# A change to a kernel

A Trainium2 kernel in Tile for eight cores. Each change is traced through the code before it is run; then its result is given, and at the end why.

## The inputs

From the reference program:

~~~python
D_MODEL = 1024
BATCH = 1
SEQ = 256
DEPTH = 1
GRID_W = 64
CTX_LEN = 256
HEAD_DIM = 64
D_MIX = D_MODEL
NA_HEADS = (D_MIX // 2) // HEAD_DIM
NA_WIDTH = NA_HEADS * HEAD_DIM
NA_WIN_R = 8
NA_WIN_C = 16
DIFF_QK = HEAD_DIM
DIFF_V = 2 * DIFF_QK
DIFF_HEADS = (D_MIX - NA_WIDTH) // DIFF_V
DIFF_WIDTH = DIFF_HEADS * DIFF_V
DIFF_QK_WIDTH = 2 * DIFF_HEADS * DIFF_QK
QKV_WIDTH = 3 * NA_WIDTH + 2 * DIFF_QK_WIDTH + DIFF_WIDTH
Q_BLOCK = 128
ROPE_THETA = 10000.0
PEER_HEADS = 8
PEER_NKEYS = 128
PEER_EXPERTS = PEER_NKEYS * PEER_NKEYS
PEER_QDIM = 256
PEER_TOPK = 16
TOKEN_BLOCK = 128
N_MOD = 6
EPS = 1e-6
kernel_name = "hybrid_natten_diffattn_peer_block"
_drawn_inputs = setup_float32
def setup_float32(seed: int = 0) -> dict:
    key = jax.random.key(0)
    ks = jax.random.split(key, 16)
    nrm = lambda k, shape, s: s * jax.random.normal(k, shape, jnp.float32)
    return {
        "x": nrm(ks[0], (BATCH, SEQ, D_MODEL), 1.0),
        "c": nrm(ks[1], (BATCH, D_MODEL), 1.0),
        "ctx": nrm(ks[2], (BATCH, CTX_LEN, D_MODEL), 1.0),
        "c_ctx": nrm(ks[3], (D_MODEL,), 1.0),
        "w_ada": nrm(ks[4], (DEPTH, D_MODEL, N_MOD * D_MODEL), 0.5 * D_MODEL ** -0.5),
        "b_ada": nrm(ks[5], (DEPTH, N_MOD * D_MODEL), 0.02),
        "g_norm": 1.0 + nrm(ks[6], (DEPTH, 4, D_MODEL), 0.02),
        "w_in": nrm(ks[7], (DEPTH, D_MODEL, QKV_WIDTH), D_MODEL ** -0.5),
        "na_rel_bias": nrm(ks[8], (DEPTH, NA_HEADS, 2 * NA_WIN_R - 1, 2 * NA_WIN_C - 1), 0.1),
        "diff_lambda": nrm(ks[9], (DEPTH, 4, DIFF_QK), 0.1),
        "diff_subln": 1.0 + nrm(ks[10], (DEPTH, DIFF_V), 0.02),
        "w_out": nrm(ks[11], (DEPTH, D_MIX, D_MODEL), D_MIX ** -0.5),
        "peer_wq": nrm(ks[12], (DEPTH, D_MODEL, PEER_HEADS * PEER_QDIM), D_MODEL ** -0.5),
        "peer_keys": nrm(ks[13], (DEPTH, PEER_HEADS, 2, PEER_NKEYS, PEER_QDIM // 2), (PEER_QDIM // 2) ** -0.5),
        "peer_u": nrm(ks[14], (DEPTH, PEER_EXPERTS, D_MODEL), D_MODEL ** -0.5),
        "peer_v": nrm(ks[15], (DEPTH, PEER_EXPERTS, D_MODEL), D_MODEL ** -0.5),
    }
def setup_float32(seed=0):
    import zlib
    import numpy as np
    out = dict(_drawn_inputs(seed))
    spreads = {}
    factors = {'na_rel_bias': 3.813, 'diff_lambda': 2.72}
    for name, (base, spread) in spreads.items():
        noise = np.random.default_rng([zlib.crc32(name.encode()), seed]).standard_normal(out[name].shape)
        drawn = base * np.exp(spread * noise) if base else spread * noise
        out[name] = __import__('jax').numpy.asarray(drawn.astype(out[name].dtype))
    for name, factor in factors.items():
        out[name] = (out[name] * factor).astype(out[name].dtype)
    return out
def setup_inputs():
    return {k: jnp.asarray(v).astype(jnp.bfloat16) for k, v in setup_float32(0).items()}
~~~

## The kernel

This version passes the check below.

~~~python
import numpy as np
import concourse.bass as bass
from concourse import mybir
A8 = ("core_a", "core_b", "hbm")
BF = mybir.dt.bfloat16
F32 = mybir.dt.float32
U32 = mybir.dt.uint32
ACTF = mybir.ActivationFunctionType
OP = mybir.AluOpType
AX = mybir.AxisListType.X
EPS = 1e-6
def input_shard_spec():
    return {
        "na_rel_bias": (None, ("core_a", "core_b"), None, None),
        "peer_wq": (None, None, A8),
        "peer_keys": (None, A8, None, None, None),
        "peer_u": (None, A8, None),
        "peer_v": (None, A8, None),
    }
def _bf16_const():
    ident = np.eye(128, dtype=np.float32)
    swap = np.zeros((128, 128), np.float32)
    for i in range(128):
        swap[i ^ 1, i] = 1.0
    iota = np.tile(np.arange(128, dtype=np.float32), (128, 1))
    w = np.arange(128) % 64
    c = np.arange(256) % 64
    cs = np.clip(w - 8, 0, 48)
    ok = (c[None] >= cs[:, None]) & (c[None] < cs[:, None] + 16)
    mask = np.where(ok, 0.0, -1e30).astype(np.float32)
    rev = np.zeros((128, 128), np.float32)
    for i in range(128):
        rev[i ^ 63, i] = 1.0
    mask = rev.T @ mask
    return np.concatenate([ident, swap, iota, mask, rev], axis=1)
def _rope_const():
    inv = (10000.0 ** (-np.arange(16, dtype=np.float32) / 16)).astype(np.float32)
    t = np.arange(256)
    ang = np.concatenate([(t // 64)[:, None] * inv, (t % 64)[:, None] * inv], -1)
    cos, sin = np.cos(ang), np.sin(ang)
    f = (np.arange(128) % 64) // 2
    sgn = np.where(np.arange(128) % 2 == 0, -1.0, 1.0)
    C = cos[:, f].T
    S = sin[:, f].T * sgn[:, None]
    rows = []
    for hf in range(2):
        o = np.concatenate([t[hf * 128:hf * 128 + 128], t[(1 - hf) * 128:(1 - hf) * 128 + 128]])
        rows.append(np.concatenate([C[:, o], S[:, o]], axis=1))
    return np.concatenate(rows, axis=0).astype(np.float32)
def kernel(tc, ins, outs):
    nc = tc.nc
    out = outs[0]
    G8 = [list(range(8))]
    V, S, P, T = nc.vector, nc.scalar, nc.gpsimd, nc.tensor
    import ml_dtypes
    cst = nc.inline_tensor(_bf16_const().astype(ml_dtypes.bfloat16), name="cst_bf")
    rope = nc.inline_tensor(_rope_const(), name="cst_rope")
    ioc = nc.inline_tensor(np.concatenate([np.arange(128), np.arange(128), np.arange(256)]).astype(np.uint32)[None], name="cst_iota")
    NOSYNC = mybir.DependencyInfo(mybir.DependencyClass.NoSync, mybir.DependencyReason.DATA)
    with tc.sbuf_pool(name="cp", bufs=1) as cp, tc.sbuf_pool(name="wk", bufs=2) as wk, \
            tc.psum_pool(name="ps", bufs=1) as pp:
        def pt(shape, dt, tag, bufs, name=None):
            return pp.tile(shape, dt, tag=tag, bufs=bufs, name=name or tag)
        def tp_tile(shape, dt=BF):
            return pt(shape, dt, "tp", 2)
        def mm_tile(shape):
            return pt(shape, F32, "mm", 4)
        def acc_tile(shape):
            return pt(shape, F32, "acc", 2)
        SYNC = mybir.DependencyInfo(mybir.DependencyClass.Sync, mybir.DependencyReason.SCHED_ONLY)
        gate = [None]
        def open_gate(src, eng=None):
            t = cp.tile([1, 1], F32, name="gate", bufs=4)
            gate[0] = (eng or P).tensor_copy(t[:], src)
        def load(dst, src):
            d = nc.sync.dma_start(out=dst, in_=src)
            if gate[0] is not None:
                tc.add_manual_dep(d.ins, gate[0].ins.name, SYNC, reason="paced load")
            return d
        epc = tc.sbuf_pool(name="ep", bufs=1)
        ep = epc.__enter__()
        cb = cp.tile([128, 768], BF, name="cb")
        ident, swap, iota, mask = cb[:, 0:128], cb[:, 128:256], cb[:, 256:384], cb[:, 384:640]
        rev = cb[:, 640:768]
        vr = cp.tile([97, 128], BF, name="vr")
        xt = ep.tile([128, 4, 1024], BF, name="xt")
        x = ins["x"][0]
        S.dma_start(out=cb[:, 0:128], in_=cst[:, 0:128])
        S.dma_start(out=vr[0:8], in_=ins["c"][0].rearrange("(k p) -> k p", p=128))
        S.dma_start(out=vr[8:16], in_=ins["c_ctx"][:].rearrange("(k p) -> k p", p=128))
        S.preload_act_table_set("natural_log_exp_and_others")
        PW = 160
        tdr = nc.dram_tensor("bias_pad", [2 * 15 * PW + 64], BF)
        tds = ep.tile([30, PW], BF, name="tds")
        V.memset(tds[:], 0.0)
        P.dma_start(out=tds[:, 64:95], in_=ins["na_rel_bias"][0].rearrange("h r c -> (h r) c"))
        P.dma_start(out=tdr[0:30 * PW].rearrange("(r c) -> r c", c=PW), in_=tds[:])
        pid = nc.sync.partition_id()
        grp, hf = pid // 2, pid % 2
        wa = ep.tile([128, 8, 256], BF, name="wa")
        wada = ins["w_ada"][0].rearrange("(k p) n -> p k n", p=128)
        nc.sync.dma_start(out=xt[:, 2:4], in_=ins["ctx"][0].rearrange("(a p) d -> p a d", p=128))
        nc.sync.dma_start(out=wa[:], in_=wada[:, :, bass.ds(pid * 256, 256)])
        nc.sync.dma_start(out=xt[:, 0], in_=x[bass.ds(hf * 128, 128), :])
        nc.sync.dma_start(out=xt[:, 1], in_=x[bass.ds(128 - hf * 128, 128), :])
        nc.sync.dma_start(out=vr[16:48], in_=ins["g_norm"][0].rearrange("n (k p) -> (n k) p", p=128))
        nc.sync.dma_start(out=vr[48:96], in_=ins["b_ada"][0].rearrange("(k p) -> k p", p=128))
        nc.sync.dma_start(out=vr[96:97], in_=ins["diff_subln"][:, :])
        wi = ep.tile([128, 8, 6, 128], BF, name="wi")
        win = ins["w_in"][0].rearrange("(k p) n -> p k n", p=128)
        def load_qk(col, base, ms=(0, 1)):
            for m in ms:
                load(wi[:, :, col, m * 64:m * 64 + 64], win[:, :, bass.ds(grp * 64 + (base + m * 256), 64)])
        def load_wi(col, base):
            load(wi[:, :, col], win[:, :, bass.ds(grp * 128 + base, 128)])
        load_qk(3, 2048, (0,))
        ones = cp.tile([128, 128], BF, name="ones")
        V.memset(ones[:], 1.0 / 1024)
        epst = cp.tile([128, 1], F32, name="epst")
        V.memset(epst[:], EPS)
        wz = ep.tile([128, 512], BF, name="wz")
        V.memset(wz[:], 0.0)
        wps = mm_tile([128, 512])
        for i in range(7):
            T.matmul(wps[:], lhsT=wz[:, 0:128], rhs=wz[:], start=True, stop=True)
        def rsqrt_(dst, src):
            S.activation(dst, src, ACTF.Ln, bias=epst[0:src.shape[0], :])
            return S.activation(dst, dst, ACTF.Exp, scale=-0.5)
        def collect(pieces, wait_each=False, **kw):
            with tc.collective(replica_groups=G8, shared_outs=[p[0] for p in pieces], sems=len(pieces)) as ccx:
                sems = list(ccx.sems)
                for n, (d, src, *own) in enumerate(pieces):
                    ccx.remote_dma_broadcast_einops(d, src, remote_sem=sems[n], **(own[0] if own else kw))
                    if wait_each:
                        ccx.wait_inc(sems[n], 16, acquire=[d])
                if not wait_each:
                    for n, (d, *_) in enumerate(pieces):
                        ccx.wait_inc(sems[n], 16, acquire=[d])
        AG = dict(repeat="R p f -> S p R f")
        A2A = dict(rearrange="R p S f -> S p R f")
        ssq = cp.tile([128, 4], F32, name="ssq")
        rst = cp.tile([128, 4], F32, name="rst")
        ssh = cp.tile([128, 1], F32, name="ssh")
        def sq_s(a, c, dst):
            scr = wk.tile([128, 1024], BF, name="scr", bufs=4)
            return S.activation(scr[:, c], xt[:, a, c], ACTF.Square, scale=1.0 / 32, accum_out=dst)
        def sq_v(a, c, dst):
            scr = wk.tile([128, 1024], BF, name="scr", bufs=4)
            return V.scalar_tensor_tensor(scr[:, c], in0=xt[:, a, c], scalar=1.0 / 1024, in1=xt[:, a, c], op0=OP.mult, op1=OP.mult, accum_out=dst)
        al = slice(0, 1024)
        sq_s(2, al, ssq[:, 2:3])
        sq_v(3, al, ssq[:, 3:4])
        tpc = tp_tile([128, 16])
        T.transpose(tpc[:], vr[0:16], ident[0:16, 0:16])
        sg = cp.tile([128, 16], F32, name="sg")
        S.activation(sg[:], tpc[:], ACTF.Exp, scale=-1.0)
        V.tensor_scalar_add(sg[:], sg[:], 1.0)
        V.reciprocal(sg[:], sg[:])
        V.tensor_mul(sg[:], sg[:], tpc[:])
        cc = cp.tile([128, 8, 2, 2], BF, name="cc")
        sgv = sg[:].rearrange("p (s k) -> p k s", s=2)
        V.tensor_copy(cc[:, :, :, 0], sgv)
        cclo = V.tensor_sub(cc[:, :, :, 1], sgv, cc[:, :, :, 0])
        rsqrt_(rst[:, 2:4], ssq[:, 2:4])
        keep = tp_tile([8, 512], F32)
        def warm(src, n, after=None):
            for _ in range(n):
                w = T.matmul(keep[:], lhsT=src, rhs=wz[:], start=True, stop=True)
                if after is not None:
                    tc.add_manual_dep(w.ins, after.ins.name, NOSYNC, reason="filler")
        warm(wz[:, 0:8], 6)
        def matvec(w, nblk, name):
            ps = acc_tile([128, nblk, 4])
            for b in range(nblk):
                for k in range(8):
                    T.matmul(ps[:, b], lhsT=w[:, k, b * 128:b * 128 + 128], rhs=cc[:, k].rearrange("p a b -> p (a b)"),
                             start=k == 0, stop=k == 7)
            m = cp.tile([128, nblk, 2], F32, name=name)
            return m, V.tensor_reduce(m[:], ps[:].rearrange("p b (s h) -> p b s h", h=2), axis=AX, op=OP.add)
        xn_ = ep.tile([128, 4, 1024], BF, name="xn_")
        xps = {}
        def normed(pr, after=None):
            for a in (pr, pr + 1):
                xi = V.tensor_scalar_mul(xn_[:, a], xt[:, a], rst[:, a:a + 1])
                if after is not None:
                    tc.add_manual_dep(xi.ins, after.ins.name, NOSYNC, reason="conditioning first")
            for kh in range(2):
                xps[pr, kh] = pt([128, 4, 256], BF, "mm", 4)
                for k in range(4):
                    for a in range(2):
                        o = (kh * 4 + k) * 128
                        T.transpose(xps[pr, kh][:, k, a * 128:a * 128 + 128], xn_[:, pr + a, o:o + 128], ident)
        mA, mAr = matvec(wa, 2, "mA")
        tpv = tp_tile([128, 97])
        tpvi = T.transpose(tpv[:], vr[:], ident[0:97, 0:97])
        normed(2, cclo)
        warm(xn_[:, 3, 0:8], 4, tpvi)
        modA = cp.tile([128, 8, 2, 2], F32, name="modA")
        collect([(modA[:].rearrange("p r b s -> p r (b s)"), mA[:].rearrange("p b s -> p (b s)"))], **AG)
        open_gate(xn_[0:1, 2, 0:1], V)
        tc.add_manual_dep(mAr.ins, gate[0].ins.name, NOSYNC, reason="gate first")
        bias = ep.tile([128, 2, 4, 64], BF, name="bias")
        xs = ep.tile([32, 1024], BF, name="xs")
        def load_bias(rl, blk):
            for h in range(2):
                off = (h * 15 + 7 - rl + 2 * blk) * PW + 16
                if blk == 1:
                    off = off - hf * (4 * PW)
                src = bass.AP(tdr, off, [[1, 64], [PW, 2], [1, 64]])
                load(bias[rl * 64:rl * 64 + 64, h, 2 * blk:2 * blk + 2, :], src)
        load_qk(3, 2048, (1,))
        load_wi(1, 512)
        load_qk(2, 1536)
        rp = ep.tile([128, 512], F32, name="rp")
        load(rp[:], rope[bass.ds(hf * 128, 128), :])
        load(cb[:, 128:768], cst[:, 128:768])
        load_wi(0, 0)
        load_bias(0, 0)
        load_wi(4, 1024)
        load_bias(1, 0)
        load_wi(5, 2560)
        load_bias(0, 1)
        load_bias(1, 1)
        waB = ep.tile([128, 8, 512], BF, name="waB")
        load(waB[:], wada[:, :, bass.ds(pid * 512 + 2048, 512)])
        dl = cp.tile([128, 256], BF, name="dl")
        load(dl[:], ins["diff_lambda"][0].rearrange("a b -> (a b)").unsqueeze(0).to_broadcast([128, 256]))
        load(xs[0:16], x[bass.ds(pid * 16, 16), :])
        load(xs[16:32], x[bass.ds(pid * 16 + 128, 16), :])
        kn = cp.tile([128, 2, 128], BF, name="kn")
        load(kn[:], ins["peer_keys"][0, 0].rearrange("t n d -> n t d"))
        wo = ep.tile([128, 8, 1024], BF, name="wo")
        for i in range(4):
            load(wo[:, :, i * 256:i * 256 + 256], ins["w_out"][0].rearrange("(k p) n -> p k n", p=128)[:, :, i * 256:i * 256 + 256])
        un = cp.tile([128, 16, 1024], BF, name="un")
        usrc = ins["peer_u"][0].rearrange("(a p) d -> p a d", p=128)
        def load_u(i):
            load(un[:, 2 * i:2 * i + 2], usrc[:, 2 * i:2 * i + 2])
        wq = cp.tile([128, 8, 256], BF, name="wq")
        iou = cp.tile([128, 512], U32, name="iou")
        hT = ep.tile([128, 8, 512], BF, name="hT")
        sq_s(0, al, ssq[:, 0:1])
        sq_s(1, slice(0, 512), ssq[:, 1:2])
        sq_v(1, slice(512, 1024), ssh[:])
        vt = cp.tile([128, 97], F32, name="vt")
        vti = V.tensor_copy(vt[:], tpv[:])
        sqa = V.tensor_add(ssq[:, 1:2], ssq[:, 1:2], ssh[:])
        tc.add_manual_dep(sqa.ins, vti.ins.name, NOSYNC, reason="conditioning first")
        rsqrt_(rst[:, 0:2], ssq[:, 0:2])
        normed(0)
        warm(xn_[:, 1, 0:8], 3)
        gT = vt[:, 16:48].rearrange("p (n k) -> p n k", n=4)
        bT = vt[:, 48:96].rearrange("p (m k) -> p m k", m=6)
        aco = cp.tile([128, 2, 8], F32, name="aco")
        sco = cp.tile([128, 2, 8], F32, name="sco")
        gb = cp.tile([128, 8], F32, name="gb")
        P.tensor_scalar_add(gb[:], bT[:, 1], 1.0)
        mAv = modA[:].rearrange("p r b s -> p s (r b)")
        P.tensor_add(aco[:], mAv[:, :, 8:16], gb[:].unsqueeze(1).to_broadcast([128, 2, 8]))
        P.tensor_mul(aco[:], aco[:], gT[:, 0].unsqueeze(1).to_broadcast([128, 2, 8]))
        P.tensor_add(sco[:], mAv[:, :, 0:8], bT[:, 0].unsqueeze(1).to_broadcast([128, 2, 8]))
        for sd, pr in ((1, 2), (0, 0)):
            for k in range(8):
                o, xh = hT[:, k, pr * 128:pr * 128 + 256], xps[pr, k // 4][:, k % 4]
                if (k < 4) == (pr == 2):
                    S.activation(o, xh, ACTF.Identity, scale=aco[:, sd, k:k + 1], bias=sco[:, sd, k:k + 1])
                else:
                    V.tensor_scalar(o, xh, scalar1=aco[:, sd, k:k + 1], scalar2=sco[:, sd, k:k + 1], op0=OP.mult, op1=OP.add)
        def proj_k(col, n, ps, k):
            T.matmul(ps[:], lhsT=wi[:, k, col], rhs=hT[:, k, 0:n], start=k == 0, stop=k == 7)
        kd_ps, ka_ps = acc_tile([128, 512]), acc_tile([128, 512])
        qd_ps, qa_ps = tp_tile([128, 128], F32), tp_tile([128, 128], F32)
        for k in range(8):
            proj_k(3, 512, kd_ps, k)
        for k in range(8):
            proj_k(2, 128, qd_ps, k)
        kraw = ep.tile([128, 256], BF, name="kraw")
        S.copy(kraw[:], kd_ps[:, 0:256])
        k1 = ep.tile([128, 256], F32, name="k1")
        V.tensor_mul(k1[:], kd_ps[:, 0:256], rp[:, 0:256])
        qraw = cp.tile([128, 128], BF, name="qraw")
        S.copy(qraw[:], qd_ps[:])
        q1 = cp.tile([128, 128], F32, name="q1")
        V.scalar_tensor_tensor(q1[:], in0=qd_ps[:], scalar=0.125, in1=rp[:, 0:128], op0=OP.mult, op1=OP.mult)
        swk, swq = mm_tile([128, 256]), mm_tile([128, 128])
        T.matmul(swk[:], lhsT=swap, rhs=kraw[:], start=True, stop=True)
        for k in range(2):
            proj_k(1, 512, ka_ps, k)
        T.matmul(swq[:], lhsT=swap, rhs=qraw[:], start=True, stop=True)
        kdT = ep.tile([128, 512], BF, name="kdT")
        S.copy(kdT[:, 256:512], kd_ps[:, 256:512])
        for k in range(2, 8):
            proj_k(1, 512, ka_ps, k)
        for k in range(8):
            proj_k(0, 128, qa_ps, k)
        k2 = ep.tile([128, 384], F32, name="k2")
        V.tensor_mul(k2[:, 0:256], swk[:], rp[:, 256:512])
        V.scalar_tensor_tensor(k2[:, 256:384], in0=swq[:], scalar=0.125, in1=rp[:, 256:384], op0=OP.mult, op1=OP.mult)
        V.tensor_add(kdT[:, 0:256], k1[:], k2[:, 0:256])
        qdT = cp.tile([128, 128], BF, name="qdT")
        qdi = V.tensor_add(qdT[:], q1[:], k2[:, 256:384])
        kaT = ep.tile([128, 512], BF, name="kaT")
        S.copy(kaT[:], ka_ps[:])
        sm = cp.tile([128, 4], F32, name="sm")
        mx = cp.tile([128, 4], F32, name="mx")
        rr = cp.tile([128, 4], F32, name="rr")
        es = {}
        def scores(u):
            h = u % 2
            sp = mm_tile([128, 512])
            qq, kk = (qaT, kaT) if u < 2 else (qdT, kdT)
            T.matmul(sp[:], lhsT=qq[h * 64:h * 64 + 64, :], rhs=kk[h * 64:h * 64 + 64, :], start=True, stop=u >= 2)
            if u < 2:
                T.matmul(sp[:, 0:256], lhsT=rev, rhs=bias[:, h].rearrange("p a c -> p (a c)"), start=False, stop=True)
            mi = V.tensor_reduce(mx[:, u:u + 1], sp[:], axis=AX, op=OP.max, negate=True)
            e = wk.tile([128, 512], BF, name="e", bufs=4)
            S.activation(e[:], sp[:], ACTF.Exp, bias=mx[:, u:u + 1], accum_out=sm[:, u:u + 1])
            V.reciprocal(rr[:, u:u + 1], sm[:, u:u + 1])
            es[u] = e
            return mi
        scores(2)
        mxi = scores(3)
        qaT = cp.tile([128, 128], BF, name="qaT")
        V.tensor_scalar_mul(qaT[:], qa_ps[:], 0.125)
        for h in range(2):
            bi = V.tensor_add(bias[:, h].rearrange("p a c -> p (a c)"), bias[:, h].rearrange("p a c -> p (a c)"), mask)
            tc.add_manual_dep(bi.ins, mxi.ins.name, NOSYNC, reason="behind the critical path")
        scores(0)
        mxl = scores(1)
        vv = ep.tile([128, 4, 256], BF, name="vv")
        eTs = {}
        def vproj(a2):
            ps = acc_tile([128, 2, 256])
            for a in range(2):
                tok = (a2 * 2 + a) * 128
                for k in range(8):
                    T.matmul(ps[:, a], lhsT=hT[:, k, tok:tok + 128], rhs=wi[:, k, 4:6].rearrange("p a b -> p (a b)"), start=k == 0, stop=k == 7)
            S.copy(vv[:, a2 * 2:a2 * 2 + 2], ps[:])
        def probsT(u):
            tp = tp_tile([128, 4, 128])
            for b in range(4):
                T.transpose(tp[:, b], es[u][:, b * 128:b * 128 + 128], ident)
            eTs[u] = wk.tile([128, 4, 128], BF, name="eT", bufs=4)
            if u in (3, 1):
                S.copy(eTs[u][:], tp[:])
            else:
                V.tensor_copy(eTs[u][:], tp[:])
        vproj(0)
        probsT(2)
        probsT(3)
        vproj(1)
        probsT(0)
        probsT(1)
        lpr = cp.tile([128, 2, 64], F32, name="lpr")
        dlv = dl[:].rearrange("p (a b c) -> p a b c", a=2, b=2)
        lpi = V.tensor_mul(lpr[:], dlv[:, :, 0], dlv[:, :, 1])
        tc.add_manual_dep(lpi.ins, mxl.ins.name, NOSYNC, reason="behind the critical path")
        ls = cp.tile([128, 2], F32, name="ls")
        V.tensor_reduce(ls[:], lpr[:], axis=AX, op=OP.add)
        S.activation(ls[:], ls[:], ACTF.Exp)
        nlam = cp.tile([128, 1], F32, name="nlam")
        V.scalar_tensor_tensor(nlam[:], in0=ls[:, 1:2], scalar=-0.2, in1=ls[:, 0:1], op0=OP.add, op1=OP.subtract)
        o_a, o_d = mm_tile([128, 128]), acc_tile([128, 256])
        for u in (2, 3, 0, 1):
            h = u % 2
            oo = o_a[:, u * 64:u * 64 + 64] if u < 2 else o_d[:, h * 128:h * 128 + 128]
            vc = slice(u * 64, u * 64 + 64) if u < 2 else slice(128, 256)
            for b in range(4):
                pvm = T.matmul(oo, lhsT=eTs[u][:, b], rhs=vv[:, b, vc], start=b == 0, stop=b == 3)
        mB, _ = matvec(waB, 4, "mB")
        mBl = cp.tile([128, 4], F32, name="mBl")
        V.tensor_copy(mBl[:], mB[:, :, 0])
        modB = cp.tile([128, 8, 4], F32, name="modB")
        lr = cp.tile([128, 1], F32, name="lr")
        V.tensor_mul(lr[:], rr[:, 3:4], nlam[:])
        od1 = cp.tile([128, 128], F32, name="od1")
        V.tensor_scalar_mul(od1[:], o_d[:, 128:256], lr[:])
        od = cp.tile([128, 128], F32, name="od")
        odi = V.scalar_tensor_tensor(od[:], in0=o_d[:, 0:128], scalar=rr[:, 2:3], in1=od1[:], op0=OP.mult, op1=OP.add)
        oscr = cp.tile([128, 128], F32, name="oscr")
        os_ = cp.tile([128, 1], F32, name="os_")
        S.activation(oscr[:], od[:], ACTF.Square, scale=128 ** -0.5, accum_out=os_[:])
        rsqrt_(os_[:], os_[:])
        ob = cp.tile([128, 2, 128], BF, name="ob")
        for h in range(2):
            oi = V.tensor_scalar_mul(ob[:, 0, h * 64:h * 64 + 64], o_a[:, h * 64:h * 64 + 64], rr[:, h:h + 1])
            tc.add_manual_dep(oi.ins, odi.ins.name, NOSYNC, reason="behind the critical path")
        obi = V.tensor_scalar(ob[:, 1], od[:], scalar1=os_[:], scalar2=0.8, op0=OP.mult, op1=OP.mult)
        tpo = [tp_tile([128, 128]) for y in range(2)]
        for y in range(2):
            T.transpose(tpo[y][:], ob[:, y], ident)
        catS = cp.tile([128, 8, 2, 16], BF, name="catS")
        csi = V.tensor_copy(catS[:, :, 0], tpo[0][:].rearrange("p (s i) -> p s i", s=8))
        tc.add_manual_dep(csi.ins, obi.ins.name, NOSYNC, reason="behind the critical path")
        S.activation(catS[:, :, 1], tpo[1][:].rearrange("p (s i) -> p s i", s=8), ACTF.Copy, scale=vt[:, 96:97])
        catR = cp.tile([128, 8, 2, 16], BF, name="catR")
        collect([(modB[:], mBl[:], AG), (catR[:].rearrange("p r y i -> p r (y i)"), catS[:].rearrange("p r y i -> p r (y i)"), A2A)])
        xoT = cp.tile([128, 8, 32], F32, name="xoT")
        tpx = pt([128, 8, 32], BF, "mm", 4)
        for k in range(8):
            ti = T.transpose(tpx[:, k], xs[:, k * 128:k * 128 + 128], ident[0:32, 0:32])
            tc.add_manual_dep(ti.ins, pvm.ins.name, NOSYNC, reason="behind the critical path")
        xoi = V.tensor_copy(xoT[:], tpx[:])
        tc.add_manual_dep(xoi.ins, csi.ins.name, NOSYNC, reason="behind the critical path")
        mb = cp.tile([128, 4, 8], F32, name="mb")
        V.tensor_add(mb[:], modB[:].rearrange("p (m r) b -> p m (r b)", m=4), bT[:, 2:6])
        gg1 = cp.tile([128, 8], F32, name="gg1")
        V.tensor_mul(gg1[:], mb[:, 0], gT[:, 1])
        a2c = cp.tile([128, 8], F32, name="a2c")
        V.tensor_scalar_add(a2c[:], mb[:, 2], 1.0)
        V.tensor_mul(a2c[:], a2c[:], gT[:, 2])
        gg2 = cp.tile([128, 8], F32, name="gg2")
        V.tensor_mul(gg2[:], mb[:, 3], gT[:, 3])
        open_gate(catS[0:1, 0, 1, 0:1], V)
        load_u(0)
        load(wq[:], ins["peer_wq"][0].rearrange("(k p) n -> p k n", p=128))
        for i in range(1, 3):
            load_u(i)
        load(iou[:], ioc[0:1, :].to_broadcast([128, 512]))
        def bc(v):
            return v.unsqueeze(2).to_broadcast([128, 8, 32])
        def bt(v):
            return v.unsqueeze(1).to_broadcast([128, 8, 32])
        def token_rstd(src, name):
            sq = wk.tile([128, 8, 32], BF, name="sq")
            S.activation(sq[:], src, ACTF.Square)
            ps = acc_tile([128, 32])
            for k in range(8):
                lm = T.matmul(ps[:], lhsT=ones[:], rhs=sq[:, k], start=k == 0, stop=k == 7)
            r = cp.tile([128, 32], F32, name=name)
            return r, rsqrt_(r[:], ps[:]), lm
        y_ps = acc_tile([128, 8, 32])
        for k in range(8):
            for c in range(8):
                g, ty = c % 4, c // 4
                ym = T.matmul(y_ps[:, k], lhsT=wo[:, c, k * 128:k * 128 + 128], rhs=catR[:, 2 * g:2 * g + 2, ty], start=c == 0, stop=c == 7)
        r1, r1i, r1m = token_rstd(y_ps[:], "r1")
        yg = cp.tile([128, 8, 32], F32, name="yg")
        V.tensor_mul(yg[:], y_ps[:], bc(gg1[:]))
        xn = cp.tile([128, 8, 32], F32, name="xn")
        V.tensor_mul(xn[:], yg[:], bt(r1[:]))
        V.tensor_add(xn[:], xn[:], xoT[:])
        r2, r2i, r2m = token_rstd(xn[:], "r2")
        gl = S.preload_act_table_set("gelu_and_others")
        tc.add_manual_dep(gl.ins, r2i.ins.name, NOSYNC, reason="after the last exp")
        h2 = cp.tile([128, 8, 32], F32, name="h2")
        h2p = V.tensor_mul(h2[:], xn[:], bc(a2c[:]))
        V.tensor_mul(h2[:], h2[:], bt(r2[:]))
        h2s = [cp.tile([128, 8, 32], BF, name=f"h2s{q}") for q in range(2)]
        V.tensor_add(h2s[0][:], h2[:], bc(mb[:, 1]))
        V.tensor_add(h2[:], h2[:], bc(mb[:, 1]))
        h2l = V.tensor_sub(h2s[1][:], h2[:], h2s[0][:])
        h2g = [cp.tile([128, 8, 8, 32], BF, name=f"h2g{q}") for q in range(2)]
        collect([(h2g[q][:].rearrange("p r k t -> p r (k t)"), h2s[q][:].rearrange("p k t -> p (k t)")) for q in range(2)], **AG)
        epc.__exit__(None, None, None)
        lpc = tc.sbuf_pool(name="lp", bufs=1, reuse_waits="tile")
        lp = lpc.__enter__()
        uT = lp.tile([128, 8, 2048], BF, name="uT")
        pv = lp.tile([128, 16, 1024], BF, name="pv")
        vsrc = ins["peer_v"][0].rearrange("(a p) d -> p a d", p=128)
        open_gate(h2s[1][0:1, 0, 0:1], V)
        for i in range(3, 8):
            load_u(i)
        for i in range(2):
            load(pv[:, 4 * i:4 * i + 4], vsrc[:, 4 * i:4 * i + 4])
        def h2t(q, k):
            return h2g[q][:, :, k].rearrange("p r (h i) -> p h r i", h=2)
        kT = cp.tile([128, 2, 128], BF, name="kT")
        tpk = tp_tile([128, 2, 128])
        for p in range(2):
            T.transpose(tpk[:, p], kn[:, p], ident)
        kti = V.tensor_copy(kT[:], tpk[:])
        tc.add_manual_dep(kti.ins, csi.ins.name, NOSYNC, reason="behind the critical path")
        qh = lp.tile([128, 2, 2, 256], BF, name="qh")
        for p in range(2):
            ps = mm_tile([128, 256])
            for q in range(2):
                for k in range(8):
                    qmm = T.matmul(ps[:], lhsT=wq[:, k, p * 128:p * 128 + 128], rhs=h2t(q, k), start=(q, k) == (0, 0), stop=(q, k) == (1, 7))
            S.copy(qh[:, p, 0], ps[:])
            V.tensor_sub(qh[:, p, 1], ps[:], qh[:, p, 0])
        wlc = tc.sbuf_pool(name="wl", bufs=2, reuse_waits="tile")
        wl = wlc.__enter__()
        ucs = []
        def expert_T(e):
            tp = tp_tile([128, 8, 128])
            for k in range(8):
                ti = T.transpose(tp[:, k], un[:, e, k * 128:k * 128 + 128], ident)
                if k == 0:
                    tc.add_manual_dep(ti.ins, (r1m if e < 2 else r2m if e < 6 else spm).ins.name, NOSYNC, reason="behind the critical path")
            dst = uT[:, :, e * 128:e * 128 + 128]
            uc = V.tensor_copy(dst, tp[:]) if e in (0, 1, 3, 5) else S.copy(dst, tp[:])
            ucs.append(uc)
            if e < 2 or e == 3:
                tc.add_manual_dep(uc.ins, (h2p, h2p, None, h2l)[e].ins.name, NOSYNC, reason="behind the critical path")
        act = lp.tile([128, 16, 256], BF, name="act")
        pelast = [None]
        def chain(i, first=True):
            if first and pelast[0] is not None:
                tc.add_manual_dep(i.ins, pelast[0].ins.name, NOSYNC, reason="tensor engine order")
            pelast[0] = i
        def expert_act(e2):
            ps = mm_tile([128, 2, 256])
            for j in range(2):
                e = e2 * 2 + j
                for k in range(8):
                    m = T.matmul(ps[:, j], lhsT=uT[:, k, e * 128:e * 128 + 128], rhs=h2t(0, k), start=k == 0, stop=k == 7)
                    chain(m, (j, k) == (0, 0) and (e2 == 0 or e2 > 3))
            return S.activation(act[:, e2 * 2:e2 * 2 + 2], ps[:], ACTF.Gelu)
        for e in range(6):
            expert_T(e)
        pelast[0] = qmm
        gelus = [expert_act(0)]
        s_ps = mm_tile([128, 2, 2, 128])
        for h in range(2):
            for p in range(2):
                for q in range(2):
                    spm = T.matmul(s_ps[:, h, p], lhsT=qh[:, p, q, h * 128:h * 128 + 128], rhs=kT[:, p], start=q == 0, stop=q == 1)
                    chain(spm, (h, p, q) == (0, 0, 0))
        for e in range(6, 16):
            expert_T(e)
        gelus += [expert_act(e2) for e2 in range(1, 4)]
        tv = cp.tile([128, 2, 2, 16], F32, name="tv")
        cv = cp.tile([128, 2, 16], F32, name="cv")
        def top16(vals, src, n):
            tmp = wl.tile([128, n], F32, name=f"tk{n}")
            V.max(out=vals[:, 0:8], in_=src)
            V.match_replace(out=tmp[:], in_to_replace=vals[:, 0:8], in_values=src, imm_value=-3e38)
            V.max(out=vals[:, 8:16], in_=tmp[:])
        msg = lp.tile([128, 2, 3, 16], BF, name="msg")
        iota_k = iota[:, 0:16].unsqueeze(1).to_broadcast([128, 32, 16])
        for h in range(2):
            sc = wl.tile([128, 2, 128], F32, name="sc")
            V.scalar_tensor_tensor(sc[:].bitcast(U32), in0=s_ps[:, h].bitcast(U32), scalar=0xFFFFFF80, in1=iou[:, 0:256].rearrange("p (a b) -> p a b", a=2),
                                   op0=OP.bitwise_and, op1=OP.bitwise_or)
            for p in range(2):
                top16(tv[:, h, p], sc[:, p], 128)
            tix = wl.tile([128, 2, 16], U32, name="tix")
            V.tensor_single_scalar(tix[:], tv[:, h].bitcast(U32), 127, op=OP.bitwise_and)
            tif = wl.tile([128, 2, 16], BF, name="tif")
            V.tensor_copy(tif[:], tix[:])
            cand = wl.tile([128, 16, 16], F32, name="cand")
            V.tensor_add(cand[:], tv[:, h, 0].unsqueeze(2).to_broadcast([128, 16, 16]), tv[:, h, 1].unsqueeze(1).to_broadcast([128, 16, 16]))
            cen = wl.tile([128, 256], F32, name="cen")
            V.scalar_tensor_tensor(cen[:].bitcast(U32), in0=cand[:].rearrange("p a b -> p (a b)").bitcast(U32), scalar=0xFFFFFF00, in1=iou[:, 256:512],
                                   op0=OP.bitwise_and, op1=OP.bitwise_or)
            top16(cv[:, h], cen[:], 256)
            ab = wl.tile([128, 2, 16], U32, name="ab")
            V.tensor_scalar(ab[:, 0], cv[:, h].bitcast(U32), scalar1=4, scalar2=15, op0=OP.logical_shift_right, op1=OP.bitwise_and)
            V.tensor_single_scalar(ab[:, 1], cv[:, h].bitcast(U32), 15, op=OP.bitwise_and)
            abf = wl.tile([128, 2, 16], BF, name="abf")
            V.tensor_copy(abf[:], ab[:])
            nm = wl.tile([128, 1], F32, name="nm")
            V.tensor_scalar_mul(nm[:], cv[:, h, 0:1], -0.5)
            th = wl.tile([128, 16], F32, name="th")
            thi = S.activation(th[:], cv[:, h], ACTF.Tanh, bias=nm[:], scale=0.5)
            tc.add_manual_dep((ucs[14], gelus[1])[h].ins, thi.ins.name, NOSYNC, reason="critical path first")
            eq = wl.tile([128, 32, 16], BF, name="eq")
            V.tensor_tensor(eq[:], in0=abf[:].rearrange("p a k -> p (a k)").unsqueeze(2).to_broadcast([128, 32, 16]), in1=iota_k, op=OP.is_equal)
            eq4 = eq[:].rearrange("p (a k) b -> p a k b", a=2)
            V.tensor_mul(eq4, eq4, tif[:].unsqueeze(2).to_broadcast([128, 2, 16, 16]))
            with nc.allow_low_precision("integers below 128"):
                V.tensor_reduce(msg[:, h, 1:3].rearrange("p a k -> p (a k)"), eq[:], axis=AX, op=OP.add)
            td = wl.tile([128, 16], F32, name="td")
            V.tensor_scalar(td[:], th[:], scalar1=-1.0, scalar2=1.0, op0=OP.mult, op1=OP.add)
            V.reciprocal(td[:], td[:])
            ge = wl.tile([128, 16], F32, name="ge")
            gs = wl.tile([128, 1], F32, name="gs")
            V.scalar_tensor_tensor(ge[:], in0=th[:], scalar=1.0, in1=td[:], op0=OP.add, op1=OP.mult, accum_out=gs[:])
            V.reciprocal(gs[:], gs[:])
            V.tensor_scalar_mul(msg[:, h, 0], ge[:], gs[:])
        lst = lp.tile([16, 2, 3, 8, 16], BF, name="lst")
        collect([(lst[:, h], msg[:, h]) for h in range(2)], wait_each=True, rearrange="R (S p) f k -> S p f R k")
        open_gate(lst[0:1, 1, 0, 0, 0:1])
        for i in range(4, 8):
            load(pv[:, 2 * i:2 * i + 2], vsrc[:, 2 * i:2 * i + 2])
        iox = lp.tile([128, 128, 16], BF, name="iox")
        P.tensor_copy(iox[:], iota.unsqueeze(2).to_broadcast([128, 128, 16]))
        gRs = [lp.tile([128, 8, 16, 16], BF, name=f"gR{h}") for h in range(2)]
        gSs = []
        sls = []
        def slots(h):
            sl_ps = tp_tile([128, 3, 16])
            for f in range(3):
                m = T.transpose(sl_ps[:, f], lst[:, h, f].rearrange("p r k -> p (r k)"), ident[0:16, 0:16])
                chain(m, f == 0)
            sl = wl.tile([128, 3, 16], BF, name="sl")
            V.tensor_copy(sl[:], sl_ps[:])
            sls.append(sl)
            gSs.append(lp.tile([128, 8, 16, 16], BF, name=f"gS{h}"))
        def gates(h, t8):
            sl, gS = sls[h], gSs[h]
            ts = slice(t8 * 8, t8 * 8 + 8)
            ohs = []
            for f in (1, 2):
                oh = wl.tile([128, 128, 8], BF, name=f"oh{f}")
                V.tensor_tensor(oh[:], in0=iox[:, :, ts], in1=sl[:, f, ts].unsqueeze(1).to_broadcast([128, 128, 8]), op=OP.is_equal)
                if f == 1:
                    V.tensor_mul(oh[:], oh[:], sl[:, 0, ts].unsqueeze(1).to_broadcast([128, 128, 8]))
                ohs.append(oh)
            for t4 in range(2):
                ps = mm_tile([128, 4, 128])
                for tt in range(4):
                    t = t4 * 4 + tt
                    m = T.matmul(ps[:, tt], lhsT=ohs[1][:, :, t], rhs=ohs[0][:, :, t], start=True, stop=True)
                    chain(m, t == 0)
                t0 = t8 * 8 + t4 * 4
                S.copy(gS[:].rearrange("p s i t -> p (s i) t")[:, :, t0:t0 + 4], ps[:].rearrange("p t i -> p i t"))
        slots(0)
        slots(1)
        expert_act(4)
        gates(0, 0)
        expert_act(5)
        gates(0, 1)
        expert_act(6)
        gates(1, 0)
        gei = expert_act(7)
        gates(1, 1)
        collect([(gRs[h][:].rearrange("p r i t -> p r (i t)"), gSs[h][:].rearrange("p r i t -> p r (i t)")) for h in range(2)], wait_each=True, **A2A)
        av = act[:].rearrange("p e (h r i) -> p e h r i", h=2, i=16)
        for h in range(2):
            for e8 in (slice(0, 8), slice(8, 16)):
                V.tensor_mul(av[:, e8, h], av[:, e8, h], gRs[h][:, :, e8].rearrange("p r e i -> p e r i"))
        ll = S.preload_act_table_set("natural_log_exp_and_others")
        tc.add_manual_dep(ll.ins, gei.ins.name, NOSYNC, reason="after the last gelu")
        f_ps = acc_tile([128, 8, 32])
        prt = [lp.tile([128, 1024], BF, name=f"prt{h}") for h in range(2)]
        pieces = [(0, slice(0, 1024), un[0:16, 0:8]),
                  (1, slice(0, 512), un[0:16, 8:12].rearrange("p a d -> p (a d)").rearrange("p (r d) -> p r d", r=8)),
                  (1, slice(512, 1024), un[0:16, 12:16].rearrange("p a d -> p (a d)").rearrange("p (r d) -> p r d", r=8))]
        for h in range(2):
            for dh in range(2):
                ps = mm_tile([128, 512])
                for e in range(16):
                    T.matmul(ps[:], lhsT=act[:, e, h * 128:h * 128 + 128], rhs=pv[:, e, dh * 512:dh * 512 + 512], start=e == 0, stop=e == 15)
                o = dh * 512
                V.tensor_copy(prt[h][:, o:o + 256], ps[:, 0:256])
                S.copy(prt[h][:, o + 256:o + 512], ps[:, 256:512])
        collect([(rcv, prt[h][:, ds]) for h, ds, rcv in pieces], wait_each=True, rearrange="R (S p) f -> S p R f")
        for h, ds, rcv in pieces:
            for k in range(ds.start // 128, ds.stop // 128):
                o = k * 128 - ds.start
                for r in range(8):
                    T.matmul(f_ps[:, k, h * 16:h * 16 + 16], lhsT=rcv[:, r, o:o + 128], rhs=ident[0:16, 0:16], start=r == 0, stop=r == 7)
        r3, _, _ = token_rstd(f_ps[:], "r3")
        fg = lp.tile([128, 8, 32], F32, name="fg")
        V.tensor_mul(fg[:], f_ps[:], bc(gg2[:]))
        V.tensor_mul(fg[:], fg[:], bt(r3[:]))
        fo = lp.tile([128, 8, 32], BF, name="fo")
        V.tensor_add(fo[:], fg[:], xn[:])
        fin = lp.tile([32, 1024], BF, name="fin")
        for q in range(2):
            tpf = tp_tile([32, 512])
            for k in range(4):
                T.transpose(tpf[:, k * 128:k * 128 + 128], fo[:, q * 4 + k], ident)
            if q == 0:
                V.tensor_copy(fin[:, 0:512], tpf[:])
            else:
                S.copy(fin[:, 512:1024], tpf[:])
        falls = [uT[0:32, 2 * q:2 * q + 2].rearrange("p a d -> p (a d)").rearrange("p (r d) -> p r d", r=8) for q in range(2)]
        collect([(falls[q], fin[:, q * 512:q * 512 + 512]) for q in range(2)], wait_each=False, **AG)
        ov = out[0].rearrange("(h r i) d -> h i r d", h=2, r=8)
        for q in range(2):
            for h in range(2):
                (nc.sync, nc.scalar)[h].dma_start(out=ov[h, :, :, q * 512:q * 512 + 512], in_=falls[q][h * 16:h * 16 + 16])
        wlc.__exit__(None, None, None)
        lpc.__exit__(None, None, None)
~~~

## The check

Each version is built for the chip and then run in the instruction-level simulator with its race detector on. The run must end, and the outputs must be finite and agree with the reference within bounds. A version can fail by a data race, a semaphore race, a deadlock, NaN or inf, wrong values, a read of memory that it has not written, or a refusal by the build. The simulator fills memory that was never written with NaN and refuses most reads of bytes that still belong to an earlier tile. Tile gives a tile its slot at its first write; tiles of one tag take their slots in the order in which the code first writes them, while other ready work may be reordered; a deadlock over slots is found when the kernel is built.

## Change 1, to the kernel above

~~~diff
--- before.py
+++ after.py
@@ -32,7 +32,11 @@
     for i in range(128):
         rev[i ^ 63, i] = 1.0
     mask = rev.T @ mask
-    return np.concatenate([ident, swap, iota, mask, rev], axis=1)
+    sel = np.zeros((128, 2, 32), np.float32)
+    for p in range(128):
+        for h in range(2):
+            sel[p, h, h * 16 + p % 16] = 1.0
+    return np.concatenate([ident, swap, iota, mask, rev, sel.reshape(128, 64)], axis=1)
 def _rope_const():
     inv = (10000.0 ** (-np.arange(16, dtype=np.float32) / 16)).astype(np.float32)
     t = np.arange(256)
@@ -79,9 +83,9 @@
             return d
         epc = tc.sbuf_pool(name="ep", bufs=1)
         ep = epc.__enter__()
-        cb = cp.tile([128, 768], BF, name="cb")
+        cb = cp.tile([128, 832], BF, name="cb")
         ident, swap, iota, mask = cb[:, 0:128], cb[:, 128:256], cb[:, 256:384], cb[:, 384:640]
-        rev = cb[:, 640:768]
+        rev, sel = cb[:, 640:768], cb[:, 768:832]
         vr = cp.tile([97, 128], BF, name="vr")
         xt = ep.tile([128, 4, 1024], BF, name="xt")
         x = ins["x"][0]
@@ -213,7 +217,7 @@
         load_qk(2, 1536)
         rp = ep.tile([128, 512], F32, name="rp")
         load(rp[:], rope[bass.ds(hf * 128, 128), :])
-        load(cb[:, 128:768], cst[:, 128:768])
+        load(cb[:, 128:832], cst[:, 128:832])
         load_wi(0, 0)
         load_bias(0, 0)
         load_wi(4, 1024)
@@ -441,6 +445,12 @@
         V.tensor_mul(xn[:], yg[:], bt(r1[:]))
         V.tensor_add(xn[:], xn[:], xoT[:])
         r2, r2i, r2m = token_rstd(xn[:], "r2")
+        xhl = cp.tile([128, 2, 8, 32], BF, name="xhl")
+        P.tensor_copy(xhl[:, 0], xn[:])
+        P.tensor_sub(xhl[:, 1], xn[:], xhl[:, 0])
+        ghl = cp.tile([128, 2, 8], BF, name="ghl")
+        P.tensor_copy(ghl[:, 0], gg2[:])
+        P.tensor_sub(ghl[:, 1], gg2[:], ghl[:, 0])
         gl = S.preload_act_table_set("gelu_and_others")
         tc.add_manual_dep(gl.ins, r2i.ins.name, NOSYNC, reason="after the last exp")
         h2 = cp.tile([128, 8, 32], F32, name="h2")
@@ -463,6 +473,23 @@
             load_u(i)
         for i in range(2):
             load(pv[:, 4 * i:4 * i + 4], vsrc[:, 4 * i:4 * i + 4])
+        xnT = cp.tile([32, 1024], F32, name="xnT")
+        ggr = cp.tile([32, 1024], F32, name="ggr")
+        for dst in (ggr, xnT):
+            for c in range(2):
+                ps = mm_tile([32, 512])
+                for k in range(4):
+                    for q in range(2):
+                        kk = c * 4 + k
+                        lt = ghl[:, q, kk:kk + 1].to_broadcast([128, 32]) if dst is ggr else xhl[:, q, kk]
+                        mi = T.matmul(ps[:, k * 128:k * 128 + 128], lhsT=lt, rhs=ident, start=q == 0, stop=q == 1)
+                        if (k, q) == (0, 0):
+                            tc.add_manual_dep(mi.ins, r2m.ins.name, NOSYNC, reason="behind the critical path")
+                if dst is ggr:
+                    vi = V.tensor_copy(dst[:, c * 512:c * 512 + 512], ps[:])
+                    tc.add_manual_dep(vi.ins, h2l.ins.name, NOSYNC, reason="behind the critical path")
+                else:
+                    S.copy(dst[:, c * 512:c * 512 + 512], ps[:])
         def h2t(q, k):
             return h2g[q][:, :, k].rearrange("p r (h i) -> p h r i", h=2)
         kT = cp.tile([128, 2, 128], BF, name="kT")
@@ -607,8 +634,8 @@
                 t0 = t8 * 8 + t4 * 4
                 S.copy(gS[:].rearrange("p s i t -> p (s i) t")[:, :, t0:t0 + 4], ps[:].rearrange("p t i -> p i t"))
         slots(0)
+        expert_act(4)
         slots(1)
-        expert_act(4)
         gates(0, 0)
         expert_act(5)
         gates(0, 1)
@@ -623,40 +650,40 @@
                 V.tensor_mul(av[:, e8, h], av[:, e8, h], gRs[h][:, :, e8].rearrange("p r e i -> p e r i"))
         ll = S.preload_act_table_set("natural_log_exp_and_others")
         tc.add_manual_dep(ll.ins, gei.ins.name, NOSYNC, reason="after the last gelu")
-        f_ps = acc_tile([128, 8, 32])
         prt = [lp.tile([128, 1024], BF, name=f"prt{h}") for h in range(2)]
-        pieces = [(0, slice(0, 1024), un[0:16, 0:8]),
-                  (1, slice(0, 512), un[0:16, 8:12].rearrange("p a d -> p (a d)").rearrange("p (r d) -> p r d", r=8)),
-                  (1, slice(512, 1024), un[0:16, 12:16].rearrange("p a d -> p (a d)").rearrange("p (r d) -> p r d", r=8))]
-        for h in range(2):
-            for dh in range(2):
-                ps = mm_tile([128, 512])
-                for e in range(16):
-                    T.matmul(ps[:], lhsT=act[:, e, h * 128:h * 128 + 128], rhs=pv[:, e, dh * 512:dh * 512 + 512], start=e == 0, stop=e == 15)
-                o = dh * 512
-                V.tensor_copy(prt[h][:, o:o + 256], ps[:, 0:256])
-                S.copy(prt[h][:, o + 256:o + 512], ps[:, 256:512])
-        collect([(rcv, prt[h][:, ds]) for h, ds, rcv in pieces], wait_each=True, rearrange="R (S p) f -> S p R f")
-        for h, ds, rcv in pieces:
-            for k in range(ds.start // 128, ds.stop // 128):
-                o = k * 128 - ds.start
-                for r in range(8):
-                    T.matmul(f_ps[:, k, h * 16:h * 16 + 16], lhsT=rcv[:, r, o:o + 128], rhs=ident[0:16, 0:16], start=r == 0, stop=r == 7)
-        r3, _, _ = token_rstd(f_ps[:], "r3")
-        fg = lp.tile([128, 8, 32], F32, name="fg")
-        V.tensor_mul(fg[:], f_ps[:], bc(gg2[:]))
-        V.tensor_mul(fg[:], fg[:], bt(r3[:]))
-        fo = lp.tile([128, 8, 32], BF, name="fo")
-        V.tensor_add(fo[:], fg[:], xn[:])
+        pieces = [(0, 0, 1024), (1, 0, 512), (1, 512, 768), (1, 768, 1024)]
+        rcv = [un[:, n, 0:b - a] for n, (_, a, b) in enumerate(pieces)]
+        for h, a, b in ((0, 0, 512), (0, 512, 1024), *pieces[1:]):
+            ps = mm_tile([128, b - a])
+            for e in range(16):
+                T.matmul(ps[:], lhsT=act[:, e, h * 128:h * 128 + 128], rhs=pv[:, e, a:b], start=e == 0, stop=e == 15)
+            m = (a + b) // 2
+            if b - a == 512:
+                V.tensor_copy(prt[h][:, a:m], ps[:, 0:m - a])
+                S.copy(prt[h][:, m:b], ps[:, m - a:b - a])
+            else:
+                V.tensor_copy(prt[h][:, a:b], ps[:])
+        collect([(rcv[n], prt[h][:, a:b]) for n, (h, a, b) in enumerate(pieces)], wait_each=True, rearrange="R (S p) f -> S (R p) f")
+        chunks = [(0, 512), (512, 768), (768, 1024)]
+        fps = [acc_tile([32, 512]), acc_tile([32, 256]), mm_tile([32, 256])]
+        ss3 = cp.tile([32, 4], F32, name="ss3")
+        t3 = lp.tile([32, 1024], F32, name="t3")
         fin = lp.tile([32, 1024], BF, name="fin")
+        for c, (a, b) in enumerate(chunks):
+            T.matmul(fps[c][:], lhsT=sel[:, 0:32], rhs=rcv[0][:, a:b], start=True, stop=False)
+        for c, (a, b) in enumerate(chunks):
+            T.matmul(fps[c][:], lhsT=sel[:, 32:64], rhs=rcv[c + 1], start=False, stop=True)
+            scr = wk.tile([128, 1024], BF, name="scr", bufs=4)
+            S.activation(scr[0:32, a:b], fps[c][:], ACTF.Square, scale=1.0 / 32, accum_out=ss3[:, c:c + 1])
+            V.tensor_mul(t3[:, a:b], fps[c][:], ggr[:, a:b])
+            if c == 1:
+                V.tensor_scalar(ss3[:, 3:4], ss3[:, 0:1], scalar1=ss3[:, 1:2], scalar2=EPS, op0=OP.add, op1=OP.add)
+        r3 = cp.tile([32, 1], F32, name="r3")
+        S.activation(r3[:], ss3[:, 2:3], ACTF.Ln, bias=ss3[:, 3:4])
+        S.activation(r3[:], r3[:], ACTF.Exp, scale=-0.5)
         for q in range(2):
-            tpf = tp_tile([32, 512])
-            for k in range(4):
-                T.transpose(tpf[:, k * 128:k * 128 + 128], fo[:, q * 4 + k], ident)
-            if q == 0:
-                V.tensor_copy(fin[:, 0:512], tpf[:])
-            else:
-                S.copy(fin[:, 512:1024], tpf[:])
+            o = slice(q * 512, q * 512 + 512)
+            V.scalar_tensor_tensor(fin[:, o], in0=t3[:, o], scalar=r3[:], in1=xnT[:, o], op0=OP.mult, op1=OP.add)
         falls = [uT[0:32, 2 * q:2 * q + 2].rearrange("p a d -> p (a d)").rearrange("p (r d) -> p r d", r=8) for q in range(2)]
         collect([(falls[q], fin[:, q * 512:q * 512 + 512]) for q in range(2)], wait_each=False, **AG)
         ov = out[0].rearrange("(h r i) d -> h i r d", h=2, r=8)
~~~

### Trace

1. Hunks in the diff's order.
   - `_bf16_const` appends `sel`, 64 columns, so the constant is 832 wide.
   - `cb` widens from 768 to 832, the `sel` view is `cb[:, 768:832]`, and the load becomes `cb[:, 128:832]`.
   - New `cp` tiles `xhl` and `ghl` are written by GpSimd.
   - New `cp` tiles `xnT` and `ggr`, `[32, 1024]` F32, are filled through four `mm` PSUM tiles.
   - `slots(1)` and `expert_act(4)` swap places.
   - The tail: `f_ps`, `fg`, `fo`, `tpf` and the last `token_rstd` go. `pieces` has four entries, `rcv` spans 128 partitions of `un`, and `fps`, `ss3`, `t3` and a `[32, 1]` `r3` are new.

2. `sel` layout. `sel[p, h, h*16 + p % 16] = 1.0`, reshaped to 64 columns. For p=0, h=0 it is column 0; for p=17, h=1 it is 32+16+1=49; for p=127, h=1 it is 63. The concatenation is 128+128+128+256+128+64 = 832, and the load's columns 128 to 832 match on both sides. The first reader of `sel` is the tail matmul, which follows that tracked load.

3. Is `xhl`/`ghl` legal? `P.tensor_copy(xhl[:, 0], xn[:])` and `P.tensor_sub(xhl[:, 1], xn[:], xhl[:, 0])` read SBUF only, so the rule against GpSimd in PSUM is not touched. The subtraction reads the same partitions the copy wrote, and Tile tracks that dependency. `gg2` and `xn` have earlier writers.

4. The transposing matmuls. For `dst is ggr`, c=0, k=0: `lt = ghl[:, q, 0:1].to_broadcast([128, 32])`, `rhs=ident`, output `ps[:, 0:128]`, 32 rows. Element (m, n) is the sum over p of ghl[p]·I[p, n], which is ghl[n], and hi plus lo accumulate. For c=1, k=3, kk=7, the output is columns 384 to 512. For `xnT`, `xhl[:, q, kk]` is `[128, 32]`, giving x[n, m] by token row. Does a second `start` in one bank destroy the first column group? Each group ends (q=1) before the next k starts, and cleared bits leave data in place, so no partial sum is open. Token column m is h*16+i, the row order used by `falls`.

5. Slots of `mm`. The four new tiles precede `qh`'s two in code order. Their releases are `V.tensor_copy` after `h2l` and `S.copy`. `h2l` needs only V work from `xn`, `r2` and `mb`; nothing there waits on a later `mm` tile. `mi` waits for `r2m`, which is earlier. No cycle appears. The copies after the Gelu preload do not change correctness, since copy is filler in every set.

6. The swap. `slots(0)` chains its transposes, `expert_act(4)` chains its first matmul, then `slots(1)` chains behind it. `sl` has two slots for two live tiles, and `sl_ps` uses two `tp` slots. `expert_act(4)` needs `uT` and one `mm` slot, with none of its inputs coming from `slots(1)`. Closed.

7. The exchange. `rcv[0]` is `un[:, 0, 0:1024]`; `rcv[1]` 512 wide, `rcv[2]` and `rcv[3]` 256 wide, in rows 1, 2 and 3 of `un`. With `R (S p) f -> S (R p) f`, sender R's 16 rows land on partitions 16R to 16R+15. `un[:, 0..3]` is last read by the `expert_T` transposes of e=0..3. How the collective holds peers until then lies in the collective's own code, which is not printed; the four destinations are disjoint and each gets its own entry in `sems`.

8. The reduction. For c=0, `fps[0]` takes `sel[:, 0:32]` with `start=True`: rows 0 to 15 get the sum over R of half 0, rows 16 to 31 get zero. The second matmul, `start=False, stop=True`, adds `rcv[1]` into rows 16 to 31. c=1 pairs columns 512:768 with `rcv[2]`, c=2 pairs 768:1024 with `rcv[3]`. All three groups are open together; do their clears meet? `acc` gives two banks and `mm` a third, so each group has its own bank.

9. The norm. Each `Square` has scale 1/32, so its sum is divided by 1024. At c=1 `ss3[:, 3:4]` = ss3[0]+ss3[1]+EPS, then `Ln` takes ss3[2] with that as bias. Exp with -0.5 gives the reciprocal root. `V.tensor_mul(t3[:, a:b], fps[c][:], ggr[:, a:b])` has one PSUM input. The last op is t3·r3+xnT. The arithmetic agrees with the removed path.

10. Does SBUF hold the growth? `xnT` and `ggr` occupy 4096 bytes each; a tile on 32 partitions still reserves its bytes on all 128. So the space is added in bytes per partition, without padding.
   - `cp` before `un`: `cb` 1664, `vr` 256, `ones` 256, gates and statistics through `modA` 328, `dl` 512, `kn` 512 = 3528.
   - `un` 32768, `wq` 4096, `iou` 2048: 42440.
   - `vt` to `gb` 548, `qraw`, `q1`, `qdT` 1024, `sm`, `mx`, `rr` 48, `qaT` 256, `lpr` 512, small ones with `mB`, `mBl`, `modB` 192: 45020.
   - `od1`, `od`, `oscr` 1536, `os_` 4, `ob`, `catS`, `catR` 1536, `xoT` 1024, `mb`, `gg1`, `a2c`, `gg2` 224: 49344.
   - `yg`, `xn` 2048, `r1`, `r2` 256, `h2` 1024, `h2s` 1024, `h2g` 8192, `kT` 512, `tv`, `cv` 384: 62784.
   - New: `xhl` 1024, `ghl` 32, `xnT` 4096, `ggr` 4096, `ss3` 16, `r3` 4: 72052.

11. The other live pools at the tail. `wk`: `scr` 4×2048, `e` 4×1024, `eT` 4×1024, `sq` 2×512 = 17408. `lp`: `uT` 32768, `pv` 32768, `qh` 2048, `act` 8192, `msg` 192, `lst` 1536, `iox` 4096, `gR` 8192, `gS` 8192, `prt` 4096, `t3` 4096, `fin` 2048 = 108224. `wl`: 10408 per set (`oh1` and `oh2` 4096; `sc`, `tk256`, `cand`, `cen`, `eq` 5120; `tk128` 512; the rest 680), times 2 = 20816. `lp` replaces `ep`, but `cp`, `wk`, `lp` and `wl` are open together, since `wlc.__exit__` and `lpc.__exit__` come last.

12. Total: 72052+17408+108224+20816 = 218500. "SBUF — State Buffer" in the Trainium skill gives 224 KiB active and 16 KiB of DMA-descriptor scratch, so about 208 KiB, 212992 bytes. The excess is 5508 bytes. The earlier version: remove 9268 from `cp` (`cb` 128, the new tiles, minus the old 128-byte `r3`) and 2560 from `lp` (`t3` minus `fg` and `fo`), giving 206672, which fits. This fits a passing predecessor and a change that crosses the limit.

13. Weighing. The arithmetic, operands, PSUM groups and slot order of the changed code hold as printed. The fault is space: four pools coexist and exceed the usable partition by over 5 KiB before padding, independent of schedule. The remaining doubt is whether the allocator recovers bytes across tags or uses a smaller scratch area, neither of which is printed. The forecast is a build refusal for lack of SBUF space.

Verdict before the run: the build refuses it (chance of passing: 27 in 100).

### Result

The version was refused by the build.

~~~text
ValueError: Not enough space for pool "wl" with 20.4375 kb per partition, max_allocated=0 in MemoryType.SB. There was 14.34375 kb per partition left
Pool allocated at kernel.py:597
~~~

## Trying a fix

Steps 10 to 12 found it. The message gives pool "wl" 20.4375 kb needed and 14.34375 kb left, so 6.09375 kb (6240 bytes) must go; step 12's 5508 was before padding. `t3` can overwrite `ggr`, and `prt` can take `iox`, dead after `gates`: 8192 bytes.

~~~diff
--- before.py
+++ after.py
@@ -651,5 +651,5 @@
         ll = S.preload_act_table_set("natural_log_exp_and_others")
         tc.add_manual_dep(ll.ins, gei.ins.name, NOSYNC, reason="after the last gelu")
-        prt = [lp.tile([128, 1024], BF, name=f"prt{h}") for h in range(2)]
+        prt = [iox[:, h * 64:h * 64 + 64].rearrange("p a b -> p (a b)") for h in range(2)]
         pieces = [(0, 0, 1024), (1, 0, 512), (1, 512, 768), (1, 768, 1024)]
         rcv = [un[:, n, 0:b - a] for n, (_, a, b) in enumerate(pieces)]
@@ -668,5 +668,5 @@
         fps = [acc_tile([32, 512]), acc_tile([32, 256]), mm_tile([32, 256])]
         ss3 = cp.tile([32, 4], F32, name="ss3")
-        t3 = lp.tile([32, 1024], F32, name="t3")
+        t3 = ggr
         fin = lp.tile([32, 1024], BF, name="fin")
         for c, (a, b) in enumerate(chunks):
~~~

The space left rises from 14.34375 to 22.34375 kb, above the 20.4375 kb of "wl". The product overwrites each `ggr` element with the same access pattern that reads it, and nothing reads the old value later. Both `prt` views are disjoint halves of `iox`, whose last readers are tracked Vector compares. The remaining risk is a fault the refusal hid, such as the four-piece exchange, the broadcast stationary operand or PSUM slot order; that weighs less than the closed deficit. Chance of passing: 77 in 100.

The patched version passed the check.

The pass confirms that the space freed in `lp` is enough for `wl`, and that the rewritten tail gives values within bounds with no race found; the patched version was not run on a chip. It does not confirm the exact remainder of 22.34375 kb. The patch cures the fault and keeps every part of the change. It gives up only separate storage for `t3` and `prt`; `fin` could likewise become a view of a dead tile.

## Why change 1 failed

The rule, borne out by the refusal, is that a pool must fit beside the pools still open; a closed pool such as `ep` no longer counts. Before the change the same four pools stood open together, and only the smaller `cp` and `lp` kept `wl` within the partition. No wait or ordering could stand in for those bytes.

On a chip. The build refuses this version, so no program exists and nothing reaches a chip.

The trace in hindsight. Steps 10 to 12 decided it. The tile sums recount correctly, without padding.

The trace's excess lies 732 bytes below the shortfall reported. Padding small tiles to 32 bytes adds 112 in `wl` and likely about 460 in `cp`; the last 160 or so are not explained by the printed code. The doubt left in step 13, whether the allocator recovers bytes across tags or has a smaller scratch area, is settled by the refusal: no such relief covered the shortfall. Step 7 rested partly on the collective's unprinted code and did not carry the forecast. The patched version ran that exchange and the tail's arithmetic, and passed, which agrees with steps 7 to 9.

To carry over. When a change adds tiles to an SBUF pool, add up every pool open at the same time, the last one opened included, at full per-partition width even for `[32, 1024]` tiles, padded and times `bufs`, and compare the sum with the usable bytes of a partition.
